# A change to a kernel

A Trainium2 kernel in raw Bass. Each change is traced through the code before it is run; then its result is given, and at the end why.

## The inputs

From the reference program:

~~~python
D_MODEL = 1024
BATCH = 1
SEQ = 256
DEPTH = 2
N_GMLP_GROUPS = 8
GMLP_GROUP_DIM = 64
GMLP_WIDTH = N_GMLP_GROUPS * GMLP_GROUP_DIM
CHUNK = 128
N_SB_HEADS = 8
SB_HEAD_DIM = 64
SB_WIDTH = N_SB_HEADS * SB_HEAD_DIM
SB_BLOCK = 128
EVEN_IN_WIDTH = 2 * GMLP_WIDTH + 3 * SB_WIDTH
EVEN_MIX_WIDTH = GMLP_WIDTH + SB_WIDTH
CONV_WIDTH = D_MODEL
CONV_K = 3
N_GROUPS = 4
EXPERTS_PER_GROUP = 8
N_EXPERTS = N_GROUPS * EXPERTS_PER_GROUP
EXPERT_TOP_K = 2
EXPERT_FF = 512
EPS = 1e-6
N_EVEN = (DEPTH + 1) // 2
N_ODD = DEPTH // 2
kernel_name = "hybrid_gmlp_stickbreak_shortconv_hmoe"
_drawn_inputs = setup_inputs
def setup_inputs(seed: int = 0) -> dict:
    key = jax.random.key(seed)
    ks = jax.random.split(key, 18)
    f32 = jnp.float32
    nrm = lambda k, shape, scale: jax.random.normal(k, shape, f32) * scale
    return {
        "x": jax.random.normal(ks[0], (BATCH, SEQ, D_MODEL), f32),
        "even_w_in": nrm(ks[1], (N_EVEN, D_MODEL, EVEN_IN_WIDTH), D_MODEL ** -0.5),
        "even_w_out": nrm(ks[2], (N_EVEN, EVEN_MIX_WIDTH, D_MODEL), EVEN_MIX_WIDTH ** -0.5),
        "gmlp_w_s": nrm(ks[3], (N_EVEN, N_GMLP_GROUPS, CHUNK, CHUNK), CHUNK ** -0.5),
        "gmlp_b_s": 1.0 + nrm(ks[4], (N_EVEN, N_GMLP_GROUPS, CHUNK), 0.1),
        "gmlp_v_gain": 1.0 + nrm(ks[5], (N_EVEN, N_GMLP_GROUPS, GMLP_GROUP_DIM), 0.05),
        "odd_w_in": nrm(ks[6], (N_ODD, D_MODEL, 3 * CONV_WIDTH), D_MODEL ** -0.5),
        "odd_conv_w": nrm(ks[7], (N_ODD, CONV_K, CONV_WIDTH), CONV_K ** -0.5),
        "odd_w_out": nrm(ks[8], (N_ODD, CONV_WIDTH, D_MODEL), CONV_WIDTH ** -0.5),
        "norm_mix": 1.0 + nrm(ks[9], (DEPTH, D_MODEL), 0.05),
        "norm_ffn": 1.0 + nrm(ks[10], (DEPTH, D_MODEL), 0.05),
        "router_group": nrm(ks[11], (DEPTH, D_MODEL, N_GROUPS), D_MODEL ** -0.5),
        "router_expert": nrm(ks[12], (DEPTH, N_GROUPS, D_MODEL, EXPERTS_PER_GROUP), D_MODEL ** -0.5),
        "w_gate": nrm(ks[13], (DEPTH, N_EXPERTS, D_MODEL, EXPERT_FF), D_MODEL ** -0.5),
        "w_up": nrm(ks[14], (DEPTH, N_EXPERTS, D_MODEL, EXPERT_FF), D_MODEL ** -0.5),
        "w_down": nrm(ks[15], (DEPTH, N_EXPERTS, EXPERT_FF, D_MODEL), EXPERT_FF ** -0.5),
        "norm_final": 1.0 + nrm(ks[16], (D_MODEL,), 0.05),
    }
def setup_inputs(seed=0):
    import zlib
    import numpy as np
    out = dict(_drawn_inputs(seed))
    spreads = {}
    factors = {}
    for name, (base, spread) in spreads.items():
        noise = np.random.default_rng([zlib.crc32(name.encode()), seed]).standard_normal(out[name].shape)
        drawn = base * np.exp(spread * noise) if base else spread * noise
        out[name] = __import__('jax').numpy.asarray(drawn.astype(out[name].dtype))
    for name, factor in factors.items():
        out[name] = (out[name] * factor).astype(out[name].dtype)
    return out
~~~

## The kernel

This version passes the check below. Parts that the changes do not touch are left out, as marked.

~~~python
from contextlib import ExitStack, contextmanager
import concourse.bass as bass
from concourse import mybir
F32 = mybir.dt.float32
F32R = mybir.dt.float32r
BF16 = mybir.dt.bfloat16
I32 = mybir.dt.int32
ALU = mybir.AluOpType
ACT = mybir.ActivationFunctionType
AX_X = mybir.AxisListType.X
P = 128
D = 1024
S = 256
TT = S // P
# ... lines 15 to 20 left out
NE = G * EG
FF = 512
CAP = 32
NP = P // CAP
FP = FF // NP
DP = D // NP
# ... lines 27 to 89 left out
def trunk(nc, x_in, even_first, even_second, even_w_in, even_w_out, gmlp_w_s, gmlp_b_s, columns,
          odd_first, odd_w_in, odd_w_out, norm_gains, router, expert_weights_in, last_down, norm_final, out):
    with ExitStack() as ctx:
# ... lines 93 to 96 left out
        def sb_halves(name, cols, pieces=1):
            with ExitStack() as first:
                halves = [first.enter_context(nc.sbuf_tensor(f"{name}_halves{i}", [P, cols // pieces], F32R))
# ... lines 100 to 150 left out
        cmb = temp(TT * P)
        yy = temp(DP)
# ... lines 153 to 199 left out
        quarter_landed = [sem(f"quarter_landed{j}") for j in range(NP)]
# ... lines 201 to 235 left out
        gate_ready = sem("gate_ready")
        o_ready = sem("o_ready")
        pc_ready, pc_taken = sem("pc_ready"), sem("pc_taken")
        ph_ready, y_made = sem("ph_ready"), sem("y_made")
        pb_ready = sem("pb_ready")
        logits_ready, tops_ready, exps_ready = sem("logits_ready"), sem("tops_ready"), sem("exps_ready")
        chosen_ready, rank_ready, extra_ready = sem("chosen_ready"), sem("rank_ready"), sem("extra_ready")
        counts_ready = sem("counts_ready")
        sel_ready, gathered = sem("sel_ready"), sem("gathered")
        xg_turned, xg_ready = sem("xg_turned"), sem("xg_ready")
        wsel_ready, cmb_turned, cmb_ready = sem("wsel_ready"), sem("cmb_turned"), sem("cmb_ready")
        gu_ready, silu_ready, h_ready = sem("gu_ready"), sem("silu_ready"), sem("h_ready")
        hhT_ready, y_ready, yy_ready = sem("hhT_ready"), sem("y_ready"), sem("yy_ready")
        xs = [{n: sem(f"x{n}{l}") for n in (
            "landed", "gate", "sel", "gathered", "raw", "xg", "gu", "silu", "h", "hhT", "turned", "evac", "y", "yy", "done")}
            for l in range(2)]
        block = ctx.enter_context(nc.Block())
        def slot(n):
            return ring[:, place(n) * SLOT:(place(n) + 1) * SLOT]
        def wide(n):
            return slot(n).rearrange("p (k f) -> p k f", k=K)
        def tall(n):
            return slot(n).rearrange("p (j d) -> p j d", j=4)
        def lo_slot(n):
            return spare_halves[:, :] if n == L_EVEN else slot_halves[place(n)][:, :]
        def hi_slot(n):
            return slot_halves[place(n - LAG)][:, :]
        def raw_part(n, part):
            ks = pieces(n)[part]
            if n == L_EVEN:
                return w_raw[:, ks.start, :]
            return slot(n)[:, 512 * ks.start:512 * ks.stop]
        def used_up(n):
            if n == HOLE:
                return used_up(L_ODD + 1)
            for l in range(2):
                if L_MOE[l] <= n < L_MOE[l] + PER_MOE:
                    n -= L_MOE[l]
                    if n >= 3 * EARLY:
                        n += 3
                    e, mat = divmod(n, 3)
                    return (gate_used, gu_ready, y_ready)[mat], after(l, e)
            if n < L_MOE[0]:
                return ((q_ready, 2), (k_ready, 2), (vv_ready, 2), (v_ready, 2), (u_ready, 2),
                        (out_half, 1), (o_ready, TT))[n - L_EVEN]
            return ((pc_ready, 2), (ph_ready, 2), (pb_ready, 2), (pc_ready, 4), (ph_ready, 4), (pb_ready, 4),
                    (out_half, 2), (o_ready, 2 * TT + 1))[n - L_ODD]
        def is_split(n):
            return n in SPLIT
        def wait_landed(eng, n):
            eng.wait_ge(landed[place(n)], 16 * single_count(n))
        @contextmanager
        def further(eng):
            total = eng.value_load(extra[0:1, 2 * NE:2 * NE + 1], min_val=0, max_val=MAX_TOTAL)
            @contextmanager
            def each():
                with eng.Fori(0, NE) as e:
                    blocks = eng.value_load(extra[0:1, bass.ds(e, 1)], min_val=0, max_val=MAX_MORE)
                    before = eng.value_load(extra[0:1, bass.ds(e + NE, 1)], min_val=0, max_val=MAX_TOTAL)
                    with eng.If(blocks > 0):
                        with eng.Fori(0, blocks) as r:
                            yield e, r, before + r + 1
                    eng.nop()
            each.total = total
            with eng.If(total > 0):
                yield each
            eng.nop()
        def after(l, e):
            return e + (NE * l + 1)
        def after_z(l, e):
            return e + ((NE + 1) * l + 2)
        @block.sync
        def _(sp):
            def load(n, src, dst):
                sp.dma_start(dst, src).then_inc(landed[place(n)], 16)
            def fill(n, src, dst):
                former = n - RING
                if is_split(former + LAG):
                    former += LAG
                if former >= 0:
                    sp.wait_ge(*used_up(former))
                load(n, src, dst)
            def piece_of(flat, ks, width):
                run = flat[P * width * ks.start:P * width * ks.stop]
                return run.rearrange("(p k f) -> p k f", p=P, f=width)
            def load_piece(n, src, part, landed_of):
                ks = pieces(n)[part]
                sp.dma_start(wide(n)[:, ks.start:ks.stop, :], piece_of(src, ks, 512)).then_inc(landed_of[part], 16)
            def load_early(l, i, part, parts):
                w = matrix(l, EARLY, i)
                n = HK // parts
                for half in range(2):
                    k = HK * half + n * part
                    sp.dma_start(early[l][i][half].rearrange("p (k f) -> p k f", k=HK)[:, n * part:n * (part + 1), :],
                                 w[:, k:k + n, :]).then_inc(early_landed[i], 16)
            def load_spare(l):
                sp.wait_ge(*((y_ready, after(l - 1, EARLY)) if l else used_up(L_EVEN)))
                sp.dma_start(spare, matrix(l, EARLY, 2)).then_inc(spare_landed, 16)
            def matrix(l, e, mat):
                w = expert_weights_in[l, e][:, SLOT * mat:SLOT * (mat + 1)]
                return w.rearrange("p (j d) -> p j d", j=4) if mat == 2 else w.rearrange("p (k f) -> p k f", k=K)
            def buffer(n, mat):
                return tall(n) if mat == 2 else wide(n)
            def first(l, i, mat):
                n = entry(l, RING_FIRST[i]) + mat
                fill(n, matrix(l, RING_FIRST[i], mat), buffer(n, mat))
            def second(l, e):
                for mat in range(3):
                    n = entry(l, e) + mat
                    fill(n, matrix(l, e, mat), buffer(n, mat))
            def whole(l, e, i, former):
                at = third(l, (i - 1) % TRI)
                sp.wait_ge(gu_ready, after(l, former))
                sp.dma_start(ring[:, SLOT * 3 * at:SLOT * (3 * at + 2)],
                             expert_weights_in[l, e][:, 0:2 * SLOT]).then_inc(pair_landed[at], 16)
                sp.wait_ge(y_ready, after(l, former))
                sp.dma_start(ring[:, SLOT * (3 * at + 2):SLOT * (3 * at + 3)],
                             expert_weights_in[l, e][:, 2 * SLOT:3 * SLOT]).then_inc(landed[3 * at + 2], 16)
            def turns(l, start, stop):
                with sp.Fori(start, stop) as b:
                    for i in range(TRI):
                        whole(l, b * TRI + i, i, b * TRI + (i - TRI))
            def overflow(l):
                X = xs[l]
                sp.wait_ge(extra_ready, l + 1)
                with further(sp) as each:
                    with each() as (e, r, n):
                        for mat in range(3):
                            sp.wait_ge(X[("done", "gate", "gu")[mat]], n)
                            src = matrix(l, e, mat)
                            if mat < 2:
                                dst = xb.rearrange("p (k f) -> p k f", k=K)
                            else:
                                dst = xb.rearrange("p (j d) -> p j d", j=4)
                            sp.dma_start(dst, src).then_inc(X["landed"], 16)
            def experts(l):
                if l:
                    first(l, 2, 2)
                    load_spare(l)
                first(l, 0, 0)
                first(l, 0, 1)
                if l == 0:
                    load_spare(l)
                first(l, 0, 2)
                first(l, 1, 0)
                if l == 0:
                    first(l, 1, 1)
                sp.wait_ge(*((even_lo, 6), (pb_ready, 4))[l])
                load_early(l, 0, 0, 1)
                first(l, 1, 2 - l)
                first(l, 2, 1 - l)
                load_early(l, 1, 0, 2)
                first(l, 1 + (l == 0), 2 * l)
                first(l, 2, 2 - l)
# ... lines 390 to 406 left out
                for j in range(NP):
# ... lines 408 to 476 left out
        def _(act):
# ... lines 478 to 641 left out
            def expert(l, e):
# ... lines 643 to 645 left out
                act.activation(cmb, BB[:, 0:S], ACT.Copy).then_inc(cmb_ready, 1)
                act.wait_ge(y_ready, after(l, e))
                act.activation(yy, YB[:, 0:DP], ACT.Copy).then_inc(yy_ready, 1)
            def last_experts(l):
                for e in LAST_TWO:
                    act.wait_ge(gu_ready, after(l, e))
                    act.activation(sg, GU[:, 0:FP], ACT.Silu).then_inc(silu_ready, 1)
                    if e == LAST_TWO[1]:
                        act.wait_ge(y_ready, after(l, LAST_TWO[0]))
                        act.activation(yy, YB[:, 0:DP], ACT.Copy).then_inc(yy_ready, 1)
                    act.wait_ge(cmb_turned, after(l, e))
                    act.activation(cmb, BB[:, 0:S], ACT.Copy).then_inc(cmb_ready, 1)
# ... lines 658 to 673 left out
            def more_experts(l):
                X = xs[l]
                act.wait_ge(extra_ready, l + 1)
                with further(act) as each:
                    with each() as (e, r, n):
# ... lines 679 to 681 left out
                        act.activation(cmb, BB[:, 0:S], ACT.Copy).then_inc(X["evac"], 1)
                        act.wait_ge(X["y"], n)
                        act.activation(yy, YB[:, 0:DP], ACT.Copy).then_inc(X["yy"], 1)
# ... lines 685 to 712 left out
        def _(dve):
# ... lines 714 to 989 left out
                link(dve.tensor_tensor(over, counts.unsqueeze(2).to_broadcast([P, NE, MAX_MORE]),
                                       limits.unsqueeze(1).to_broadcast([P, NE, MAX_MORE]), ALU.is_gt))
            def more_blocks(l):
                link(dve.tensor_reduce(more, over, AX_X, ALU.add))
                for buf in sums:
                    link(dve.memset(buf, 0.0))
                link(dve.tensor_copy(sums[0][:, HALO:], more))
                step, n = 1, 0
                while step < NE:
                    src, dst = sums[n % 2], sums[(n + 1) % 2]
                    link(dve.tensor_tensor(dst[:, HALO:], src[:, HALO:], src[:, HALO - step:HALO - step + NE], ALU.add))
                    step, n = 2 * step, n + 1
                total = sums[n % 2]
                link(dve.tensor_copy(extra[:, 0:NE], more))
                link(dve.tensor_tensor(extra[:, NE:2 * NE], total[:, HALO:], more, ALU.subtract))
                link(dve.tensor_copy(extra[:, 2 * NE:], total[:, HALO + NE - 1:]))
                dve.sem_inc(extra_ready, 1)
            def at(e, t):
                return (e + t * (NE + 1))
            def turn_h(to=hhT):
                return dve.transpose(to.rearrange("p (j c) -> p j c", j=NP), hh.rearrange("p (q j) -> p j q", j=NP))
            def choose(i, ranks, e):
                for t in range(TT):
                    last = dve.tensor_scalar(sel[:, t, CAP * i:CAP * (i + 1)], ranks, pos[:, bass.ds(at(e, t), 1)],
                                             rstd[:, t:t + 1], ALU.is_equal, ALU.mult)
                return last
            def turn_gathered(i):
                return dve.transpose(xg[:, i, :, :], XB[:, 0:DP].rearrange("p (q k) -> p k q", k=K))
            def gain_gathered(l, i):
                return dve.tensor_tensor(xg[:, i, :, :], xg[:, i, :, :],
                                         gains[:, 2 * l + 1, :].unsqueeze(2).to_broadcast([P, K, CAP]), ALU.mult)
            def weigh(l, e):
                for t in range(TT):
                    c = at(e, t)
                    last = dve.tensor_scalar(wsel[:, t, :].rearrange("p (n c) -> p n c", n=NP),
                                             count[:, 1:CAP + 1].unsqueeze(1).to_broadcast([P, NP, CAP]),
                                             pos[:, bass.ds(c, 1)], cw[:, bass.ds(c, 1)], ALU.is_equal, ALU.mult)
                return last
            def gather(l, e, i):
                dve.wait_ge(gathered, after(l, e))
                turn_gathered(i).then_inc(xg_turned, 1)
                dve.wait_ge(xg_turned, after(l, e))
                gain_gathered(l, i).then_inc(xg_ready, 1)
            def expert(l, T, i, last=False):
                e = T * TRI + i
                if not last:
                    choose((i + 1) % TRI, count[:, 1:CAP + 1], e + 1).then_inc(sel_ready, 1)
                dve.wait_ge(gu_ready, after(l, e))
                dve.wait_ge(silu_ready, after(l, e))
                dve.tensor_tensor(hh, GU[:, FP:2 * FP], sg, ALU.mult).then_inc(h_ready, 1)
                dve.wait_ge(h_ready, after(l, e))
                turn_h(last_hhT if last else hhT).then_inc(hhT_ready, 1)
                if last:
                    dve.wait_ge(y_ready, after(l, e))
                    dve.tensor_copy(yy, YB[:, 0:DP]).then_inc(yy_ready, 1)
                else:
                    gather(l, e + 1, (i + 1) % TRI)
                    dve.wait_ge(cmb_turned, after(l, e))
                    weigh(l, e + 1).then_inc(wsel_ready, 1)
            def moe(l):
                update(l)
                for t in range(TT):
                    copy_turned(l, t)
                invert(l, 1)
                fillers()
                route(l)
                choose(0, count[:, 1:CAP + 1], 0).then_inc(sel_ready, 1)
                gather(l, 0, 0)
                expert_weights(l)
                over_capacity(l)
                weigh(l, 0).then_inc(wsel_ready, 1)
                dve.memset(cmb, 0.0).then_inc(cmb_ready, 1)
                dve.memset(yy, 0.0).then_inc(yy_ready, 1)
                more_blocks(l)
                for start, stop in ((0, MIDDLE), (MIDDLE, TURNS)):
                    with dve.Fori(start, stop) as b:
                        for i in range(TRI):
                            expert(l, b, i)
                    if start == 0:
                        more_experts(l)
                for e in range(TURNS * TRI, NE):
                    expert(l, e // TRI, e % TRI, last=e == NE - 1)
            def more_experts(l):
                X = xs[l]
                with further(dve) as each:
                    dve.wait_ge(wsel_ready, after(l, PAUSE + 1))
                    with each() as (e, r, n):
                        dve.wait_ge(X["done"], n)
                        ranks = count[:, bass.ds((r + 1) * CAP + 1, CAP)]
                        choose(SPARE_XG, ranks, e)
                        for t in range(TT):
                            c = at(e, t)
                            last = dve.tensor_scalar(wsel[:, t, :].rearrange("p (n c) -> p n c", n=NP),
                                                     ranks.unsqueeze(1).to_broadcast([P, NP, CAP]),
                                                     pos[:, bass.ds(c, 1)], cw[:, bass.ds(c, 1)], ALU.is_equal, ALU.mult)
                        last.then_inc(X["sel"], 1)
                        dve.wait_ge(X["gathered"], n)
                        turn_gathered(SPARE_XG).then_inc(X["raw"], 1)
                        dve.wait_ge(X["raw"], n)
                        gain_gathered(l, SPARE_XG).then_inc(X["xg"], 1)
                        dve.wait_ge(X["gu"], n)
                        dve.wait_ge(X["silu"], n)
                        dve.tensor_tensor(hh, GU[:, FP:2 * FP], sg, ALU.mult).then_inc(X["h"], 1)
                        dve.wait_ge(X["h"], n)
                        turn_h().then_inc(X["hhT"], 1)
                    dve.wait_ge(X["done"], each.total + 1)
                    weigh(l, PAUSE + 1).then_inc(X["sel"], 1)
                    dve.memset(yy, 0.0).then_inc(X["sel"], 1)
            norm_even(0)
            even()
            moe(0)
            norm_even(2)
            odd()
            moe(1)
            dve.wait_ge(o_ready, 2 * (TT + 1))
            wait_landed(dve, L_GAIN)
            gain = slot(L_GAIN)[:, 0:D].rearrange("p (c d) -> p c d", c=NP)
            for h in (1, 0):
                if h == 0:
                    dve.wait_ge(squared, 1)
                for t in range(TT):
                    last = dve.tensor_tensor(fin[:, t, :].rearrange("p (c d) -> p c d", c=NP)[:, 2 * h:2 * h + 2, :],
                                             psum[:, 2 * h:2 * h + 2, DP * t:DP * (t + 1)], gain[:, 2 * h:2 * h + 2, :], ALU.mult)
                last.then_inc(gained, 1)
            dve.wait_ge(squared, 2)
            dve.tensor_tensor(ssq[:, :], half_ssq[:, 0:2], half_ssq[:, 2:4], ALU.add).then_inc(ssq_ready, 1)
            dve.wait_ge(std_ready, 2 * TT + 1)
            dve.reciprocal(rstd[:, :], ssq[:, :]).then_inc(final_rstd, 1)
            dve.wait_ge(gained, 2)
            dve.wait_ge(final_rstd, 1)
            dve.tensor_scalar(fin[:, 0, :], fin[:, 0, :], rstd[:, 0:1], None, ALU.mult).then_inc(scaled, 1)
        @block.tensor
        def _(pe):
            def column_block(t, k):
                return x[:, t, :].rearrange("p (q k) -> p k q", k=K)[:, k, :]
            def turn_x_odd():
                def turn_x(j, t):
                    for kk in range(2):
                        last = pe.transpose(bank[4 + j][:, kk * S + t * P:kk * S + (t + 1) * P],
                                            column_block(t, 2 * j + kk), ident[:, :])
                    if t:
                        last.then_inc(turned, 1)
                pe.wait_ge(x_ready, TT)
                pe.wait_ge(x_act, TT)
                for j in range(4):
                    for t in range(TT):
                        turn_x(j, t)
            def turn_new_x(t):
                for k in range(K):
                    last = pe.transpose(bank[4 + 2 * t + k // HK][:, P * (k % HK):P * (k % HK + 1)],
# ... lines 1140 to 1149 stand in the diff
            PAIRS = ((0, 0), (0, 1), (1, 0))
            def halves(n, **dims):
                form = "p (k f) -> p k f" if "k" in dims else "p (j d) -> p j d"
                return [w.rearrange(form, **dims) for w in (hi_slot(n), lo_slot(n))]
            def channels(n, banks, ready, between=None):
                l = int(n >= L_ODD)
                first = is_first(n)
                w, h = halves(n, k=K), (hT_hi, hT_lo[l])
                def product(c, k, a, b):
                    return pe.matmul(bank[banks[c // 2]][:, (c % 2) * S:(c % 2 + 1) * S],
                                     w[a][:, k, P * c:P * (c + 1)], h[b][:, k, :],
                                     start=k == 0 and a + b == 0 and not (first and c % 2),
                                     stop=k == K - 1 and a == 1, skip_group_check=first)
                def last_product(c, k, last):
                    if c % 2 and k == K - 1:
                        last.then_inc(ready, 1)
                if not first:
                    pe.wait_ge(w_lo, split_whole(n))
                    for c in range(4):
                        for k in range(K):
                            for a, b in PAIRS:
                                last = product(c, k, a, b)
                        last_product(c, K - 1, last)
                        if between and c == 2:
                            between()
                    return
                for part, ks in enumerate(pieces(n)):
                    if n == L_EVEN:
                        pe.wait_ge(w_hi, split_count(n, part))
                        pe.wait_ge(hi_made, part + 1)
                        for (a, b), (made, count) in zip(PAIRS, ((None, 0), (lo_made, part + 1), (w_lo, split_count(n, part)))):
                            if made:
                                pe.wait_ge(made, count)
                            for c in range(4):
                                for k in ks:
                                    last = product(c, k, a, b)
                                if a:
                                    last_product(c, ks[-1], last)
                        continue
                    pe.wait_ge(w_lo, split_count(n, part))
                    if n != L_EVEN + 1:
                        pe.wait_ge(lo_made, len(PIECES) * l + part + 1)
                    for c in range(4):
                        for k in ks:
                            for a, b in PAIRS:
                                last = product(c, k, a, b)
                        last_product(c, ks[-1], last)
                    if between:
                        between(part)
            def tokens(n, banks, ready, between):
                w, h = halves(n, k=K), (hT_hi, hT_lo[0])
                for t in range(TT):
                    for k in range(K):
                        if t == 0 and k % HK == 0:
                            pe.wait_ge(w_lo, split_count(n, k // HK))
                        for a, b in PAIRS:
                            last = pe.matmul(bank[banks[t]][:, :], h[a][:, k, P * t:P * (t + 1)], w[b][:, k, :],
                                             start=k == 0 and a + b == 0, stop=k == K - 1 and a == 1)
                    last.then_inc(ready, 1)
                    if t == 0:
                        between()
            def project_out(n, l, wait_rows):
                mix = (mix_hi[l], mix_lo[l])
                for r in range(2):
                    w = halves(n + r, j=4)
                    pe.wait_ge(w_lo, split_whole(n + r))
                    order = [(j, t, c) for j in range(4) for t in range(TT) for c in range(2)] if r == 0 else \
# ... lines 1217 to 1234 left out
            def even():
# ... lines 1236 to 1242 left out
                def scores(h0):
                    for h in range(h0, h0 + 4, 2):
                        one_of_two = h % 4 // 2
                        for keys in range(2):
                            for r in range(2):
# ... lines 1248 to 1250 left out
                                pe.matmul(bank[2 * keys + r][:, n * one_of_two:n * (one_of_two + 1)],
                                          kT[rows64, c, lo:lo + P], qT[rows64, c, lo:S],
                                          start=one_of_two == 0, stop=False, skip_group_check=True)
                    for keys in range(2):
                        for r in range(2):
                            n = S - P * keys
                            diagonals = bank[2 * keys + r][:, 0:2 * n].rearrange("p (b t) -> p b t", b=2)[:, :, 0:P]
                            last = pe.matmul(diagonals, ident16[:, :], diag16[:, :].unsqueeze(1).to_broadcast([P, 2, P]),
                                             start=False, stop=False, skip_group_check=True)
                    last.then_inc(z_ready, 1)
                def suffixes(g):
                    for r in range(2):
                        pe.wait_ge(sp_ready, 3 * g + r + 2)
                        pe.matmul(bank[r][:, :], nlin[:, :], att[r], start=False, stop=False, skip_group_check=True)
                    pe.wait_ge(low_lo_made, g + 1)
                    for r in range(2):
                        for half in (low_hi, low_lo):
                            two = half[:, S * r:S * (r + 1)]
                            later = bank[r][:, :].rearrange("p (b t) -> p b t", b=2)[:, :, P:S]
                            last = pe.matmul(later, nones_r[:, :], two.rearrange("p (b t) -> p b t", b=2), start=False,
                                             stop=half is low_lo, skip_group_check=True)
                        last.then_inc(s_ready, 1)
                    for half in (low_hi, low_lo):
                        for r in range(2):
                            last = pe.matmul(bank[2 + r][:, 0:S], nlin_r[:, :], half[:, S * r:S * (r + 1)], start=False,
                                             stop=half is low_lo, skip_group_check=True)
                    last.then_inc(s_ready, 1)
                def values(h0, b):
                    pe.wait_ge(a_ready, 3 * (h0 // 4 + 1))
                    for h in range(h0, h0 + 4, 2):
                        for keys in range(2):
                            for one in (h, h + 1):
                                lo = P * keys
                                n, i = S - lo, h % 4 // 2
                                a = att[2][:, S * (one % 2):S * (one % 2 + 1)] if keys else att[one % 2]
                                o = bank[b][HD * (one % 2):HD * (one % 2 + 1), S * (h % 4 // 2):S * (h % 4 // 2 + 1)]
                                last = pe.matmul(o[:, lo:S], vv[:, keys, HD * one:HD * (one + 1)],
                                                 a[:, n * i:n * (i + 1)], start=keys == 0,
                                                 stop=keys == 1, skip_group_check=True)
                    last.then_inc(av_ready, 1)
                def first_scores():
                    pe.wait_ge(scales_ready, 1)
                    pe.wait_ge(q_taken, 2)
                    pe.wait_ge(k_taken, 2)
                    scores(0)
                tokens(L + 2, (4, 5), vv_ready, first_scores)
                tokens(L + 3, (6, 7), v_ready, lambda: suffixes(0))
                pe.wait_ge(vv_taken, 2)
                pe.wait_ge(v_gelu, 1)
                values(0, 6)
                scores(4)
                channels(L + 4, (4, 5), u_ready, between=lambda: suffixes(1))
                pe.wait_ge(av_taken, 1)
                pe.wait_ge(v_gelu, 2)
                pe.wait_ge(ws_ready, 2)
                pe.wait_ge(vn_ready, 2)
                for j in range(4):
                    for c in range(2):
                        for g in (2 * j, 2 * j + 1):
                            last = pe.matmul(bank[6 + j // 2][HD * (g % 2):HD * (g % 2 + 1),
                                                              S * (j % 2) + P * c:S * (j % 2) + P * (c + 1)],
                                             v[:, c, HD * g:HD * (g + 1)], ws[:, g, :], start=True, stop=True)
                    if j % 2:
                        last.then_inc(gate_ready, 1)
                pe.wait_ge(u_scaled, 1)
                values(4, 4)
                project_out(L + 5, 0, lambda j: pe.wait_ge(even_lo, j + 1 if j < 4 else 4 + (j - 2) // 2))
            def odd():
                L = L_ODD
                for s in range(2):
                    if s:
                        pe.wait_ge(pc_taken, 2)
                    channels(L + 3 * s, (0, 1), pc_ready)
                    if s == 0:
                        scales(1)
                    if s:
                        pe.wait_ge(y_made, 2)
                    channels(L + 3 * s + 1, (2, 3), ph_ready)
                    if s:
                        pe.wait_ge(mix_made, 2)
                    channels(L + 3 * s + 2, (4, 5), pb_ready)
                pe.wait_ge(y_made, 4)
                project_out(L + 6, 1, lambda j: pe.wait_ge(mix_lo_made, j // 2 + 1))
            def gate_up(w_of, block_of, lo):
                for k in range(K):
                    for part in range(NP):
                        last = pe.matmul(GU[CAP * part:CAP * (part + 1), lo:lo + FP], block_of(k),
                                         w_of(k)[:, FP * part:FP * (part + 1)], start=k == 0, stop=k == K - 1)
                return last
            def down(w, h=hhT, wait_part=None):
                for f in range(NP):
                    if wait_part:
                        wait_part(f)
                    for part in range(NP):
# ... lines 1345 to 1356 stand in the diff
                    last = pe.transpose(BB[:, P * t:P * (t + 1)], wsel[:, t, :], ident[:, :])
                return last
            def gather(i):
                for t in range(TT):
                    for part in range(NP):
# ... lines 1362 to 1378 stand in the diff
                pe.wait_ge(sel_ready, after(l, e + 1))
                gather((i + 1) % TRI).then_inc(gathered, 1)
            def expert(l, e, i, wait_weights, w_of, w_down):
                gate_and_up(l, e, wait_weights, w_of, i)
                combine(l, e)
                gather_next(l, e, i)
                pe.wait_ge(hhT_ready, after(l, e))
                wait_weights(2)
                down(w_down).then_inc(y_ready, 1)
            def first_expert(l, e):
                n = entry(l, e)
                expert(l, e, e, lambda mat: wait_landed(pe, n + mat), lambda mat: lambda k: wide(n + mat)[:, k, :],
                       tall(n + 2))
            def early_expert(l):
                halves = [[w.rearrange("p (k f) -> p k f", k=HK) for w in early[l][mat]] for mat in range(2)]
                def wait_weights(mat):
                    if mat < 2:
                        pe.wait_ge(early_landed[mat], (32, 64)[mat] * (l + 1))
                    else:
                        pe.wait_ge(spare_landed, 16 * (l + 1))
                expert(l, EARLY, EARLY, wait_weights, lambda mat: lambda k: halves[mat][k // HK][:, k % HK, :], spare)
            def apart_expert(l, T, i):
                n = entry(l, TRI + i)
                def wait_weights(mat):
                    pe.wait_ge(landed[place(n + mat)], (T + (single_count(n + mat) - 1)) * 16)
                expert(l, T * TRI + i, i, wait_weights, lambda mat: lambda k: wide(n + mat)[:, k, :], tall(n + 2))
            def paired_expert(l, T, i):
                n = entry(l, FINE + i)
                def wait_weights(mat):
                    if mat == 0:
                        pe.wait_ge(pair_landed[place(n) // 3], (T + (whole_count(l, FINE + i) - ROLLED)) * 16)
                    elif mat == 2:
                        pe.wait_ge(landed[place(n + 2)], (T + (single_count(n + 2) - ROLLED)) * 16)
                expert(l, T * TRI + i, i, wait_weights, lambda mat: lambda k: wide(n + mat)[:, k, :], tall(n + 2))
            def last_experts(l):
                e, f = LAST_TWO
                n, z = entry(l, e), entry(l, f)
                gate_and_up(l, e, lambda mat: wait_landed(pe, n + mat), lambda mat: lambda k: wide(n + mat)[:, k, :], e % TRI)
                combine(l, e)
                gather_next(l, e, e % TRI)
                pe.wait_ge(hhT_ready, after(l, e))
                gate_and_up(l, f, lambda mat: wait_landed(pe, z + mat), lambda mat: lambda k: wide(z + mat)[:, k, :], f % TRI)
                wait_landed(pe, n + 2)
                down(tall(n + 2)).then_inc(y_ready, 1)
                combine(l, f)
                pe.wait_ge(hhT_ready, after(l, f))
                down(tall(z + 2), last_hhT, lambda part: pe.wait_ge(quarter_landed[part], 16 * (l + 2))).then_inc(y_ready, 1)
            def moe(l):
                pe.wait_ge(x_new, 3 * l + 1)
                turn_new_x(0)
                pe.wait_ge(x_new, 3 * l + 3)
                turn_new_x(1)
                pe.wait_ge(router_ready, 1)
                for t in range(TT):
                    pe.wait_ge(xT_act, TT * l + t + 1)
                    pe.wait_ge(xT_dve, TT * l + t + 1)
                    for k in range(K):
# ... lines 1436 to 1442 stand in the diff
                pe.matmul(ranks[:, NE:2 * NE], ones16[:, :], chosen[:, 0, :], start=True, stop=False)
                pe.matmul(ranks[:, NE:2 * NE], below16[:, :], chosen[:, 1, :], start=False, stop=True).then_inc(rank_ready, 1)
# ... lines 1445 to 1454 stand in the diff
                    else:
                        first_expert(l, e)
                with pe.Fori(1, ROLLED) as T:
                    for i in range(TRI):
                        apart_expert(l, T, i)
# ... lines 1460 to 1465 stand in the diff
                        paired_expert(l, T, i)
                last_experts(l)
                scatter_result(l, NE - 1).then_inc(o_ready, 1)
            def more_experts(l):
                X = xs[l]
                pe.wait_ge(extra_ready, l + 1)
                with further(pe) as each:
                    xw, xt = xb.rearrange("p (k f) -> p k f", k=K), xb.rearrange("p (j d) -> p j d", j=4)
                    scatter_result(l, PAUSE).then_inc(X["done"], 1)
                    with each() as (e, r, n):
                        pe.wait_ge(X["sel"], n)
                        gather(SPARE_XG).then_inc(X["gathered"], 1)
                        pe.wait_ge(X["xg"], n)
                        for mat in range(2):
                            pe.wait_ge(X["landed"], n * 48 - 16 * (2 - mat))
                            gate_up(lambda k: xw[:, k, :], lambda k: xg[:, SPARE_XG, k, :], FP * mat).then_inc(X[("gate", "gu")[mat]], 1)
                        turn_wsel().then_inc(X["turned"], 1)
                        pe.wait_ge(X["evac"], n)
                        pe.wait_ge(X["hhT"], n)
                        pe.wait_ge(X["landed"], n * 48)
                        down(xt).then_inc(X["y"], 1)
                        pe.wait_ge(X["yy"], n)
                        scatter().then_inc(X["done"], 1)
                    pe.wait_ge(X["sel"], each.total + 2)
            pe.wait_ge(nones_ready, 1)
            keep_busy(9)
            even()
            moe(0)
            turn_x_odd()
            odd()
            moe(1)
def kernel(**inputs):
    import numpy as np
    import concourse.bacc as bacc
    from concourse.bass_utils import run_bass_kernel_spmd
    given = {name: np.asarray(a) for name, a in inputs.items()}
    def column_blocks(w):
        return w.reshape(P, K, -1, 512).transpose(2, 0, 1, 3)
    def row_blocks(w):
        return w.reshape(-1, 4, P, D).transpose(0, 2, 1, 3)
    def by_partition(rows):
        return rows.reshape(len(rows), P, -1).transpose(1, 0, 2)
    taps = given["odd_conv_w"][0].reshape(CONV * K, P).T
    v_gains = given["gmlp_v_gain"][0].reshape(4, P).T
    router_expert = given["router_expert"].transpose(0, 2, 1, 3).reshape(2, D, NE)
    even_in, odd_in = column_blocks(given["even_w_in"][0]), column_blocks(given["odd_w_in"][0])
    def in_pieces(block, cuts):
        return np.concatenate([block[:, ks.start:ks.stop].ravel() for ks in cuts])
    laid_out = {
        "x": given["x"],
        "even_first": in_pieces(np.concatenate([given["x"][0].T.reshape(P, K, S), even_in[2]], axis=2), OPENING),
        "even_second": in_pieces(even_in[3], QUARTERS),
        "even_w_in": even_in,
        "even_w_out": row_blocks(given["even_w_out"][0]),
        "gmlp_w_s": given["gmlp_w_s"][0].transpose(2, 0, 1),
        "gmlp_b_s": given["gmlp_b_s"],
        "columns": np.concatenate([taps, v_gains], axis=1),
        "odd_first": in_pieces(odd_in[2], QUARTERS),
        "odd_w_in": odd_in,
        "odd_w_out": row_blocks(given["odd_w_out"][0]),
        "norm_gains": by_partition(np.stack([given[name][l] for l in range(2) for name in ("norm_mix", "norm_ffn")])),
        "router": np.concatenate([given["router_group"], router_expert], axis=2).reshape(2, P, K, G + NE).transpose(1, 0, 2, 3),
        "expert_weights": np.concatenate([given[name].reshape(2, NE, P, SLOT) for name in ("w_gate", "w_up", "w_down")], axis=3),
        "last_down": given["w_down"][:, NE - 1].reshape(2, P, NP, D).transpose(0, 2, 1, 3),
        "norm_final": given["norm_final"],
    }
    nc = bacc.Bacc("TRN2", target_bir_lowering=False, num_devices=1, dynamic_dma_scratch_size=256)
# ... lines 1533 to 1540 left out
~~~

## The check

Each version is built for the chip and then run in the instruction-level simulator with its race detector on. The run must end, and the outputs must be finite and agree with the reference within bounds. A version can fail by a data race, a semaphore race, a deadlock, NaN or inf, wrong values, a read of memory that it has not written, or a refusal by the build. The simulator fills memory that was never written with NaN and refuses most reads of bytes that still belong to an earlier tile.

## Change 1, to the kernel above

~~~diff
--- before.py
+++ after.py
@@ -1140,10 +1140,10 @@
                                         column_block(t, k), ident[:, :])
                     if k % HK == HK - 1:
                         last.then_inc(x_turned, 1)
-            def put_x(t, parts):
-                for part in parts:
+            def put_x(t):
+                for part in range(NP):
                     pe.matmul(bank[part][:, DP * t:DP * (t + 1)], ident[:, :], x[:, t, DP * part:DP * (part + 1)],
-                              start=t == 0, stop=False, skip_group_check=True)
+                              start=False, stop=False, skip_group_check=True)
             def keep_busy(times):
                 for _ in range(times):
                     pe.matmul(bank[0][:, 0:P], nones[:, :], nones[:, :], start=True, stop=True)
@@ -1345,12 +1345,12 @@
                         last = pe.matmul(YB[CAP * part:CAP * (part + 1), 0:DP], h[:, CAP * f:CAP * (f + 1)],
                                          w[:, f, DP * part:DP * (part + 1)], start=f == 0, stop=f == NP - 1)
                 return last
-            def scatter():
+            def scatter(first=False):
                 for t in range(TT):
                     for part in range(NP):
                         r = slice(CAP * part, CAP * (part + 1))
                         last = pe.matmul(bank[part][:, DP * t:DP * (t + 1)], cmb[r, P * t:P * (t + 1)], yy[r, :],
-                                         start=False, stop=False, skip_group_check=True)
+                                         start=first and t == 0, stop=False, skip_group_check=True)
                 return last
             def turn_wsel():
                 for t in range(TT):
@@ -1362,17 +1362,18 @@
                         last = pe.matmul(XB[CAP * part:CAP * (part + 1), 0:DP], sel[:, t, CAP * i:CAP * (i + 1)],
                                          x[:, t, DP * part:DP * (part + 1)], start=t == 0, stop=t == TT - 1)
                 return last
-            def scatter_result(l, e):
+            def scatter_result(l, e, first=False):
                 pe.wait_ge(yy_ready, after_z(l, e))
                 pe.wait_ge(cmb_ready, after_z(l, e))
-                return scatter()
+                return scatter(first)
             def gate_and_up(l, e, wait_weights, w_of, i):
                 pe.wait_ge(xg_ready, after(l, e))
                 for mat, used in enumerate((gate_used, gu_ready)):
                     wait_weights(mat)
                     gate_up(w_of(mat), lambda k: xg[:, i, k, :], FP * mat).then_inc(used, 1)
             def combine(l, e):
-                scatter_result(l, e - 1)
+                if not isinstance(e, int) or e:
+                    scatter_result(l, e - 1, first=isinstance(e, int) and e == 1)
                 pe.wait_ge(wsel_ready, after(l, e))
                 turn_wsel().then_inc(cmb_turned, 1)
             def gather_next(l, e, i):
@@ -1436,7 +1437,7 @@
                         last = pe.matmul(bank[4 + t][:, 0:G + NE], xT[:, k, P * t:P * (t + 1)], rw[:, l, k, :],
                                          start=k == 0, stop=k == K - 1)
                     last.then_inc(logits_ready, 1)
-                put_x(0, range(NP))
+                keep_busy(6)
                 pe.wait_ge(chosen_ready, TT * (l + 1))
                 ranks = XB[:, RANKS:RANKS + TT * NE]
                 pe.matmul(ranks[:, 0:NE], below16[:, :], chosen[:, 0, :], start=True, stop=True)
@@ -1445,10 +1446,10 @@
                 for t in range(TT):
                     last = pe.matmul(BB[:, 0:NE], ones16[:, :], chosen[:, t, :], start=t == 0, stop=t == TT - 1)
                 last.then_inc(counts_ready, 1)
-                put_x(1, range(0, NP // 2))
+                keep_busy(2)
                 pe.wait_ge(sel_ready, after(l, 0))
                 gather(0).then_inc(gathered, 1)
-                put_x(1, range(NP // 2, NP))
+                keep_busy(3)
                 for e in range(TRI):
                     if e == EARLY:
                         early_expert(l)
@@ -1460,6 +1461,8 @@
                 with pe.Fori(ROLLED, MIDDLE) as T:
                     for i in range(TRI):
                         paired_expert(l, T, i)
+                for t in range(TT):
+                    put_x(t)
                 more_experts(l)
                 with pe.Fori(MIDDLE, TURNS) as T:
                     for i in range(TRI):
~~~

### Trace

1. The diff, hunk by hunk.
- `put_x(t)`: always covers parts 0..3 and uses `start=False` for both t. It writes `bank[0..3]`, columns 256·t to 256·(t+1), and reads `ident` and `x`.
- `scatter(first)`: `start=first and t == 0`, same banks. It reads `cmb` and `yy`.
- `scatter_result` passes `first` on. `combine` skips the scatter for the integer e = 0 and sets `first` for the integer e = 1. The semaphores touched are `yy_ready` and `cmb_ready`.
- `moe`: `put_x(0, ...)` becomes `keep_busy(6)`. The two halves of `put_x(1, ...)` become `keep_busy(2)` and `keep_busy(3)`, which write `bank[0][:, 0:128]`.
- After the `Fori(ROLLED, MIDDLE)` loop, `put_x(0)` and `put_x(1)` are added before `more_experts(l)`.

2. Accumulate bits. In the old code `put_x(0)` opened each of banks 0..3, and `put_x(1)` relied on cleared bits. The new opener is the scatter in `combine(l, 1)`. For t = 0, parts 0..3, each matmul takes 32 rows of `cmb` and `yy` and gives [128, 256] with start True. By the Trainium skill's PSUM page, that clears the bits of the whole 2 KiB bank over the written quadrants, and here all four are written. For t = 1, columns 256:512 have clear bits, so they overwrite. The loop does every t = 0 before any t = 1, and each bank gets exactly one start. Stale `keep_busy` results in bank 0 are overwritten in columns 0:256. The sum begins correctly.

3. Is `x` still added exactly once? `put_x(0)` and `put_x(1)` run after at least experts 0..2 have been issued, with the bits set in all 512 columns, so both add. The old scatter for e = 0 added zeros, from `dve.memset(cmb, 0.0)` and `dve.memset(yy, 0.0)`, so dropping it changes no value. `gather` reads `x` throughout this stretch, so its contents must be stable there. The final sum is x plus every expert's share, only in another order.

4. Do the Python tests on e go wrong in the loops? `for e in range(TRI)` gives integers: 0 skips, 1 opens, 2 adds. `early_expert` passes the integer `EARLY`. In the `Fori` loops e is `T * TRI + i` with T a loop value, so the test `not isinstance(e, int)` sends it to the scatter with `first=False`. `last_experts` passes integers from `LAST_TWO`, both far from 0 and 1 since `scatter_result(l, NE - 1)` follows them. The closing scatter and those in `more_experts` use the default False.

5. `keep_busy` in the new places. It writes bank 0 where `put_x(0)` used to write bank 0, after the same `x_new` waits, so earlier readers of bank 0 are no nearer. The operands are `nones`, already used after `nones_ready`. Its allocation is left out. Nothing printed writes it again.

6. Waits removed with the skipped scatter. For e = 0 the old `combine` ran `pe.wait_ge(yy_ready, after_z(l, -1))` and `pe.wait_ge(cmb_ready, after_z(l, -1))`. At l = 0 both targets are 33·0 − 1 + 2 = 1, which are the increments of the two DVE memsets. At l = 1 they are 34. Those memsets are untouched by the diff and still run. Who orders them now?

7. `yy` first. ACT writes it at e = 0 after `act.wait_ge(y_ready, after(l, e))`. PE increments `y_ready` after `pe.wait_ge(hhT_ready, after(l, e))`, and DVE gives `hhT_ready` in `expert(l, 0, 0)`, later in its own queue than both memsets and past its `h_ready` wait. The VectorE queue is strict FIFO, and a further instruction plus a semaphore wait stands between. The order holds through `hhT_ready`.

8. `cmb` next. DVE order in `moe(l)` is `weigh(l, 0).then_inc(wsel_ready, 1)`, then `dve.memset(cmb, 0.0).then_inc(cmb_ready, 1)`. PE for e = 0 runs gate and up (after `xg_ready` 1, given before `weigh`), then `pe.wait_ge(wsel_ready, 1)`, then `turn_wsel().then_inc(cmb_turned, 1)`. Both waits concern DVE work issued before the memset. ACT then runs `act.activation(cmb, BB[:, 0:S], ACT.Copy).then_inc(cmb_ready, 1)`. The three lines ahead of it are left out; the sibling `last_experts` there waits on `gu_ready` and `cmb_turned` only.

9. Does another chain place the memset before that ACT copy? The `hhT_ready` wait of PE comes after `combine`, so it feeds only `y_ready`. `gu_ready` comes from PE after `xg_ready`. The weight loads wait on use counts, not on the memset. `extra_ready` is waited on by ACT only in `more_experts`, much later. No printed line passes the memset's completion to PE or ACT before the copy. In the old code the chain was memset, `cmb_ready` 1, PE scatter, `turn_wsel`, `cmb_turned`, ACT copy, and the removed wait was its only link. The two engines are independent processors ordered only by semaphores, as the Trainium skill's architecture page says.

10. The result is two unordered writes of the same 256 columns of `cmb`. A late memset would wipe expert 0's combine weights. In usual timing gate and up take many matmuls, so the memset lands first and the values come out right. The race detector judges the missing order, not the timing.

11. Is it also a semaphore fault? `cmb_ready` now gets its first and second increments from DVE and ACT in no fixed order. PE's next wait, in `combine(l, 1)`, needs `after_z(l, 0)` = 2, so it needs both. No wait of PE can be met by the wrong one of the two. The count closes this one, though the bytes of `cmb` remain contested.

12. Deadlock. All removed waits are PE's, and no increment was dropped, so later targets 2, 3 and so on are reached as before.

13. Weighing. Accumulation, values and counts hold. The missing link at expert 0 is present on every schedule in both layers, and it is met at the first ACT write of `cmb`. The forecast is a data race on `cmb` between the DVE memset and the ACT copy. The remaining doubt is the left-out ACT lines.

Verdict before the run: it fails with a data race (chance of passing: 10 in 100).

### Result

The version failed with a data race.

~~~text
RaceCondition: Single-core race (core 0)
WRITE(m) without proper synchronization with prior op WRITE(m) which is DVE instruction #124, but this WRITE is only synchronized with DVE instructions through #123.
Prior Instruction I-1542 : DVE Memset out=[dt.float32@m_set+1600:[[5128, 128], [1, 256]]] mode=Const constant=0  update:S[cmb_ready]++1
Current Instruction I-886 : ACT Activation wait:S[cmb_turned]>=R[Activation_tmp_881] out=[dt.float32@m_set+1600:[[5128, 128], [1, 256]]] in=[dt.float32@psum_set+3584:[[4096, 128], [1, 256]], 0, 1, 0] func=ActivationFunctionType.Copy  update:S[cmb_ready]++1
~~~

## Trying a fix

Steps 9 and 10 found it: `I-1542`, DVE #124, is the memset of `cmb`; `I-886` is ACT's copy, ordered only through #123. The repair must restore the `cmb_ready` link in `combine`, before `turn_wsel`, without the scatter. Step 7 already orders `yy`.

~~~diff
--- before.py
+++ after.py
@@ -1375,4 +1375,6 @@
                 if not isinstance(e, int) or e:
                     scatter_result(l, e - 1, first=isinstance(e, int) and e == 1)
+                else:
+                    pe.wait_ge(cmb_ready, after_z(l, e - 1))
                 pe.wait_ge(wsel_ready, after(l, e))
                 turn_wsel().then_inc(cmb_turned, 1)
~~~

For e = 0 the targets are 1 and 34, which only the memset can complete, since ACT's next `cmb_ready` increment follows `turn_wsel`. The memset then precedes `cmb_turned` and the copy. DVE reaches it without needing this `turn_wsel`, so no deadlock appears. A fault hidden until now could lie in `keep_busy` at layer 1, whose operand allocation is left out, or in the new `put_x` place; both look sound. Chance of passing: 88 in 100.

The patched version passed the check.

The run confirms that the restored `cmb_ready` wait is enough for the check; the patched version was not run on a chip. It cures the fault: the memset is again ordered before the copy. The skipped scatter stays skipped, but `turn_wsel()` waits for a memset whose zeros nothing reads. Placing that memset before `weigh(l, 0)`, under the `wsel_ready` wait, is another place to mend, untested, so the try's "must" is too strict.

## Why change 1 failed

The deciding rule, from the message and the Trainium skill's architecture page, is that engines are ordered only by semaphores, and unsynced concurrent access to the same memory is a real hazard. Before the change, the first scatter's `cmb_ready` wait on PE protected the two writes. On a chip, a memset landing after the copy would zero expert 0's combine weights; no chip run shows how likely that is.

The trace in hindsight. The forecast was right, for the right cause. Steps 6, 8 and 9 decided it. One side remark in step 8 is false: in ACT's `last_experts` the second of `LAST_TWO` also waits on `y_ready` before its `cmb` copy, so the waits there are not `gu_ready` and `cmb_turned` only. The forecast does not rest on it. Step 9 is wrong to call the removed `cmb_ready` wait the only link: the removed `yy_ready` wait was another, since DVE's memset of `yy` follows that of `cmb` in its queue. The change took both, so the forecast stands. Recounted: `after_z(0, -1)` is 1 and `after_z(1, -1)` is 34, which matches 1 + 32 increments in layer 0 plus the next memset. The result settles step 13's doubt about the left-out ACT lines: they add no link to the memset. Step 10's statement that the memset usually lands first was an estimate, not run. Step 13's claim for both layers follows from the code; the message names one pair. Step 7's order for `yy` is borne out by the patched version, which passed with no `yy_ready` wait restored at expert 0.

To carry over. When a change skips code that waits, such as a first-iteration consumer, list its waits and check whether they also ordered one engine's write against another engine's access to the same buffer, and whether another chain still does. If the initializer goes too, recount every target that included its increment.
